# A change to a kernel

A Trainium2 kernel in raw Bass. Each change is traced through the code before it is run; then its result is given, and at the end why.

## The inputs

From the reference program:

~~~python
D_MODEL = 1024
BATCH = 1
SEQ = 512
DEPTH = 1
MIX_WIDTH = D_MODEL
HEAD_DIM = 64
ATT_WIDTH = MIX_WIDTH // 2
ATT_HEADS = ATT_WIDTH // HEAD_DIM
IDX_HEADS = 4
IDX_DIM = HEAD_DIM
TOPK_MAX = 256
Q_BLOCK = 128
ROPE_THETA = 10000.0
INDEXER_SCALE = (IDX_HEADS ** -0.5) * (IDX_DIM ** -0.5)
SSD_WIDTH = MIX_WIDTH - ATT_WIDTH
SSD_HEAD_DIM = 64
SSD_HEADS = SSD_WIDTH // SSD_HEAD_DIM
SSD_GROUPS = 2
D_STATE = 64
CONV_WIDTH = 4
CONV_CH = SSD_WIDTH + 2 * SSD_GROUPS * D_STATE
CHUNK = 128
N_GROUPS_MOE = 4
EXPERTS_PER_GROUP = 4
N_EXPERTS = N_GROUPS_MOE * EXPERTS_PER_GROUP
TOP_K_IN_GROUP = 2
EXPERT_FF = 256
ALPHA = (2 * DEPTH) ** 0.25
BETA = (8 * DEPTH) ** -0.25
LN_EPS = 1e-5
IN_SPLIT_SIZES = (ATT_WIDTH, HEAD_DIM, HEAD_DIM, IDX_HEADS * IDX_DIM, IDX_DIM, IDX_HEADS, SSD_WIDTH, CONV_CH, SSD_HEADS)
IN_WIDTH = sum(IN_SPLIT_SIZES)
IN_SPLIT_POINTS = tuple(int(v) for v in np.cumsum(IN_SPLIT_SIZES)[:-1])
BLOCK = 128
EPS = 1e-6
MLA_HEADS = 8
MLA_NOPE = 64
def setup_inputs(seed=0):
    out = dict(first_inputs(seed))
    for name, value in second_inputs(seed + 1).items():
        if name != "x":
            out[name + "_2"] = value
    return out
def setup_inputs(seed=0):
    import zlib
    import numpy as np
    out = dict(_drawn_inputs(seed))
    spreads = {}
    factors = {'conv_b': 2.947,
     'b_route_group': 4.511,
     'b_route_expert': 4.594,
     'norm_attn_2': 4.921,
     'b_gate_2': 14.94,
     'norm_ckv_2': 3.734,
     'q_norm_mla_2': 5.187,
     'k_norm_mla_2': 4.442,
     'q_norm_dil_2': 4.383,
     'k_norm_dil_2': 5.154,
     'b_router_group_2': 19.601,
     'b_router_expert_2': 30.57,
     'norm_ffn_2': 6.447}
    for name, (base, spread) in spreads.items():
        noise = np.random.default_rng([zlib.crc32(name.encode()), seed]).standard_normal(out[name].shape)
        drawn = base * np.exp(spread * noise) if base else spread * noise
        out[name] = jnp.asarray(drawn.astype(out[name].dtype))
    for name, factor in factors.items():
        out[name] = (out[name] * factor).astype(out[name].dtype)
    return out
~~~

## The kernel

This version passes the check below. Parts that the changes do not touch are left out, as marked.

~~~python
from contextlib import ExitStack, nullcontext
import numpy as np
import concourse.bass as bass
from concourse import mybir
F32 = mybir.dt.float32
BF16 = mybir.dt.bfloat16
F32R = mybir.dt.float32r
I32 = mybir.dt.int32
U32 = mybir.dt.uint32
ALU = mybir.AluOpType
ACT = mybir.ActivationFunctionType
AX = mybir.AxisListType.X
P = 128
SEQ = 512
TT = SEQ // P
DM = 1024
KD = DM // P
HD = 64
# ... lines 19 to 28 left out
MLA_D = 96
# ... lines 30 to 39 left out
VECS = [("dt_bias", 8), ("a_log", 8), ("d_skip", 8), ("ssd_norm_w", 512), ("ln1_g", DM), ("ln1_b", DM),
# ... lines 41 to 65 left out
def constants():
# ... lines 67 to 73 left out
    rot = np.zeros((P, P))
# ... lines 75 to 82 left out
    c["cos"] = np.tile(np.cos(ang).T, (4, 1))
    c["sin"] = np.tile(np.sin(ang).T, (4, 1))
# ... lines 85 to 102 left out
    def __init__(self, eng, sem, start=0):
        self.eng, self.sem, self.n = eng, sem, start
# ... lines 105 to 108 left out
class Core:
# ... lines 110 to 118 left out
    def sem(self, name):
        self.uid += 1
        sem = self.held.enter_context(self.nc.semaphore(f"{name}_{self.uid}"))
        self.held_sems.append(sem)
        return sem
# ... lines 124 to 132 left out
    def sb(self, ctx, name, shape, dt=F32):
        return ctx.enter_context(self.nc.sbuf_tensor(name, shape, dt))
    def ps(self, ctx, name, shape=(P, 512), dt=F32):
        return ctx.enter_context(self.nc.psum_tensor(name, list(shape), dt))
    def turned_rows(self, ctx, name):
        self.rows_held = ctx.enter_context(ExitStack())
        self.xh, self.xl = (self.sb(self.rows_held, f"{name}_{x}", [P, KD, SEQ], F32R) for x in ("hi", "lo"))
    def weight_buffers(self, ctx, name):
        self.w = self.sb(ctx, f"{name}_w", [P, 2, KD, 512])
        self.w_ring = [self.sb(ctx, f"{name}_w_{x}", [P, 4, 512], F32R) for x in ("hi", "lo")]
# ... lines 143 to 149 left out
    def c(self, name):
        a, w = CONST_AT[name]
        return self.consts[:, a:a + w]
# ... lines 153 to 158 left out
def bc(ap, axis, n):
    shape = list(ap.shape)
    shape.insert(axis, n)
    return ap.unsqueeze(axis).broadcast_to(shape)
# ... lines 163 to 170 left out
def transpose_split(k, name, src, dst, blocks):
    nc = k.nc
    with ExitStack() as s:
        bank = [k.ps(s, f"{name}_bank{i}") for i in range(4)]
        turned, hi_ready, lo_ready = (k.sem(f"{name}_{n}") for n in ("turned", "hi", "lo"))
        with nc.Block() as block:
# ... lines 177 to 186 left out
            def _(act):
                for b in range(blocks):
                    act.wait_ge(turned, b + 1)
                    hi, lo = dst(b)
                    act.activation(hi, bank[b % 4][0:hi.shape[0], :], ACT.Copy).then_inc(hi_ready, 1)
            @block.vector
            def _(dve):
                for b in range(blocks):
                    hi, lo = dst(b)
# ... lines 196 to 198 left out
def transpose_tiles(k, name, src, dst, blocks):
    nc = k.nc
    with ExitStack() as s:
        bank = k.ps(s, f"{name}_bank", (P, 4, 512))
        turned = k.sem(f"{name}_turned")
        copied = [k.sem(f"{name}_copied_{e}") for e in ("vector", "scalar")]
# ... lines 205 to 244 left out
def project1(k, ctx):
    nc, d = k.nc, k.d
    NB = ROPE_BLOCKS + CONV_BLOCKS + 1
    with ExitStack() as s:
# ... lines 249 to 256 left out
        turned = [k.ps(s, f"proj_rot{i}") for i in range(2)]
# ... lines 258 to 372 left out
                    dve.tensor_tensor(part[:, 0, :], raw[:, r % 2, :], k.c("cos"), ALU.mult).then_inc(dve_step, 1)
                    dve.wait_ge(rot_done, r + 1)
                    dve.tensor_tensor(part[:, 1, :], turned[r % 2][:], k.c("sin"), ALU.mult).then_inc(dve_step, 1)
# ... lines 376 to 394 left out
def select_keys(k, ctx):
# ... lines 396 to 403 left out
    with ExitStack() as s1:
        relu = k.sb(s1, "relu", [P, 4, SEQ])
        iw = k.sb(s1, "iw", [P, TT, IDX_HEADS])
        bank = [k.ps(s1, f"idx_bank{i}") for i in range(4)]
# ... lines 408 to 410 left out
        with nc.Block() as block:
            @block.tensor
            def _(pe):
                for u, (tt, h) in enumerate(units):
                    if u >= 4:
                        pe.wait_ge(relued, u - 3)
                    lo = HD * (h % 2)
# ... lines 418 to 452 left out
        for tt in tiles:
            ins = dve.max(best[:, tt], scores[tt][:])
        step(ins)
        for tt in tiles:
# ... lines 457 to 463 left out
        for tt in tiles[:-1]:
# ... lines 465 to 471 left out
def attention(k, name, units, out, group=8, stats=None, sync=None, aside=None, fill=lambda st: 0):
# ... lines 473 to 477 left out
    with ExitStack() as s:
# ... lines 479 to 490 left out
        scores, maxed, probs_ready, turned, pT_ready, summed, out_free, rden_ready = (
            k.sem(f"{name}_{x}") for x in ("scores", "maxed", "probs", "turned", "pT", "summed", "outfree", "rden"))
        with nc.Block() as block:
# ... lines 494 to 535 left out
            def _(act):
                for j, u in enumerate(units):
# ... lines 538 to 541 left out
                    act.activation(probs[:, j % NP, 0:w], sbank[j % NS][:, 0:w], ACT.Exp, bias=nmax(j),
                                   accum_out=den(j)).then_inc(probs_ready, 1)
# ... lines 544 to 570 left out
def state_space(k, ctx):
# ... lines 572 to 575 left out
    with ExitStack() as s:
        bank = k.ps(s, "xs_bank", (P, 4, 512))
        turned, copied = k.sem("xs_turned"), [k.sem("xs_copied_v"), k.sem("xs_copied_s")]
# ... lines 579 to 601 left out
    with ExitStack() as s2:
# ... lines 603 to 605 left out
        X = k.sb(s2, "ssd_x", [P, 2, 512])
# ... lines 607 to 691 left out
                    pool.tensor_tensor(At[:, u % 2], bc(k.c("after"), 1, 4), bc(A[:, c, 4 * g:4 * g + 4], 2, P),
                                       ALU.mult).then_inc(at_ready, 1)
# ... lines 694 to 804 left out
def layer_norm(k, name, x, g, b, stats, prefetch=None):
    nc = k.nc
    with ExitStack() as s:
# ... lines 808 to 811 left out
        vec_in, var_ready, sd_ready, step_d = (k.sem(f"{name}_{n}") for n in ("vecin", "var", "sd", "step"))
        with nc.Block() as block:
# ... lines 814 to 835 left out
            def _(act):
                act.wait_ge(var_ready, 1)
                act.activation(sd[:, 1, :], sd[:, 0, :], ACT.Sqrt).then_inc(sd_ready, 1)
def rms_rows(k, name, x, out, gain, width=DM, eps=EPS, then=(), prefetch=None):
    nc = k.nc
    with ExitStack() as s:
        vec = k.sb(s, f"{name}_gain", [P, width])
        sq = k.sb(s, f"{name}_sq", [P, 2, width])
        m = k.sb(s, f"{name}_ms", [P, 4, TT])
        vec_in, summed, sd_ready, ms_ready, step_d = (k.sem(f"{name}_{n}") for n in ("vecin", "sum", "sd", "ms", "step"))
        with nc.Block() as block:
            @block.sync
            def _(sp):
                sp.dma_start(vec[:], k.vec(gain)).then_inc(vec_in, 16)
# ... lines 850 to 854 left out
            def _(act):
                for tt in range(TT):
                    act.activation(sq[:, tt % 2, :], x(tt), ACT.Square, accum_out=m[:, 0, tt:tt + 1]).then_inc(summed, 1)
                    act.wait_ge(summed, tt + 1)
                act.wait_ge(ms_ready, 1)
                act.activation(m[:, 2, :], m[:, 1, :], ACT.Sqrt).then_inc(sd_ready, 1)
            @block.vector
            def _(dve):
                step = Chain(dve, step_d)
                dve.wait_ge(summed, TT)
# ... lines 865 to 867 left out
                dve.wait_ge(vec_in, 16)
                for tt in range(TT):
                    step(dve.scalar_tensor_tensor(out(tt), x(tt), m[:, 3, tt:tt + 1], vec[:], ALU.mult, ALU.mult))
def head_rms(k, ctx, name, count, head, then=None):
    H, D = head(0)[0].shape[2:]
    sq = k.sb(ctx, f"{name}_sq", [P, 2, H, D])
    ms, root, total = (k.sb(ctx, f"{name}_{n}", [P, TT, H]) for n in ("ms", "root", "total"))
# ... lines 875 to 882 left out
    def last(dve, step, i):
        x, gain, _ = head(i)
        step(dve.reciprocal(total[:], root[:]))
        for tt in range(TT):
# ... lines 887 to 891 left out
def project(k, name, lhsT, chunks, evac, ahead=0, then=(), after=None, turn=None, aside=None, aside_act=None):
    nc = k.nc
    n = len(chunks)
    RING = 4
# ... lines 896 to 900 left out
    NBANK = 6 if turns else 8
    with ExitStack() as s:
        banks = [k.ps(s, f"{name}_bank{i}") for i in range(NBANK)]
        tbanks = [k.ps(s, f"{name}_tbank{i}") for i in range(8 - NBANK)]
        finished, turned, turn_out, first_done, middle_done = (
            k.sem(f"{name}_{x}") for x in ("finished", "turned", "turn_out", "first", "middle"))
        afters, first, middle, last = after or (0, None, None, None)
        hi_ready, lo_ready, piece_done, done, free, step_d = (
            k.sem(f"{name}_{x}") for x in ("hi", "lo", "piece", "done", "free", "step"))
        with nc.Block() as block:
# ... lines 911 to 922 left out
            def take_turned(act, j):
                for b in turned_after(j):
                    act.wait_ge(turned, b + 1)
                    o = turn_dst(b // 4, b % 4)
                    act.activation(o, tbanks[b % 2][0:o.shape[0], :], ACT.Copy).then_inc(turn_out, 1)
            @block.scalar
            def _(act):
                for i in range(n):
                    slot, round_ = (q0 + i) % 2, (q0 + i) // 2
                    act.wait_ge(k.w_in[slot], 16 * (round_ + 1))
                    for c in range(kd):
                        j = i * kd + c
                        if j >= RING:
                            take_turned(act, j - RING)
                            act.wait_ge(piece_done, j - RING + 1)
# ... lines 938 to 942 left out
                        act.activation(wh[:, j % RING, 0:width[i]], k.w[:, slot, c, 0:width[i]],
                                       ACT.Copy).then_inc(hi_ready, 1)
# ... lines 945 to 958 left out
            def _(pe):
                for i in range(n):
                    for c in range(kd):
                        j = i * kd + c
                        pe.wait_ge(lo_ready, j + 1)
                        for tt in range(TT):
                            u = i * TT + tt
                            if c == 0 and u >= NBANK:
                                pe.wait_ge(free, u - NBANK + 1)
# ... lines 968 to 970 left out
                            if c < kd - 1 and tt == TT - 1:
                                ins.then_inc(piece_done, 1)
                            elif c == kd - 1 and tt < TT - 1:
                                ins.then_inc(done, 1)
                        if c == kd - 1:
                            ins.then_inc(piece_done, 1)
                        for b in turned_after(j):
                            pe.wait_ge(finished, i)
                            if b >= 2:
                                pe.wait_ge(turn_out, b - 1)
# ... lines 981 to 983 left out
                            ins.then_inc(turned, 1)
            @block.vector
            def _(dve):
# ... lines 987 to 989 left out
                for i in range(n):
                    for tt in range(TT):
                        if tt < TT - 1:
                            dve.wait_ge(done, i * (TT - 1) + tt + 1)
                        else:
                            dve.wait_ge(piece_done, kd * (i + 1))
                        evac(dve, step, i, tt, banks[(i * TT + tt) % NBANK]).then_inc(free, 1)
                        dve.wait_ge(free, i * TT + tt + 1)
                    if i < afters:
                        if first:
                            first(dve, step, i).then_inc(first_done, 1)
                        else:
                            dve.sem_inc(first_done, 1)
                        if last:
                            dve.wait_ge(middle_done, i + 1)
                            last(dve, step, i)
                            dve.sem_inc(finished, 1)
# ... lines 1007 to 1021 left out
def route(k, name, E, G, S, router, ctx, rows, x_store, late=None):
# ... lines 1023 to 1030 left out
    with ExitStack() as s:
        wr, bv, in_ready = router
        wrh, wrl = (k.sb(s, f"{name}_wr{x}", [P, KD, W], F32R) for x in ("hi", "lo"))
# ... lines 1034 to 1041 left out
        OH = k.sb(s, f"{name}_oh", [P, 2, TT, G, PG])
        picked = k.sb(s, f"{name}_picked", [P, 2, TT, E])
        M = k.sb(s, f"{name}_m", [P, TT, E])
        extra, cum, base, zero, counts = (k.sb(s, f"{name}_{n}", [P, E]) for n in ("extra", "cum", "base", "zero",
# ... lines 1046 to 1057 left out
        (logits_done, step_d, diff_ready, exp_ready, m_ready, rank_done, oh_ready, tok_done) = (
            k.sem(f"{name}_{n}") for n in ("logits", "step", "diff", "exp", "mready", "rank", "oh", "tok"))
        with nc.Block() as block:
# ... lines 1061 to 1069 left out
            def _(pe):
# ... lines 1071 to 1082 left out
                flat = M[:].rearrange("p t e -> p (t e)")
                pe.matmul(totals[:, 0:TT * E], k.c("ones"), flat, start=True, stop=True)
                pe.matmul(rbank[:, 0:TT * E], k.c("before"), flat, start=True, stop=True).then_inc(rank_done, 1)
# ... lines 1086 to 1098 left out
            def _(act):
                act.wait_ge(logits_done, 1)
                act.activation(lT[:], lbank[0:W, :], ACT.Copy).then_inc(lT_ready, 1)
# ... lines 1102 to 1106 left out
            def _(dve):
# ... lines 1108 to 1125 left out
                dve.tensor_tensor(g_diff[:], gl, bc(group_max[:], 2, G), ALU.subtract).then_inc(diff_ready, 1)
# ... lines 1127 to 1134 left out
                flat = OH[:].rearrange("p i t g e -> p i t (g e)")
                dve.tensor_tensor(M[:], flat[:, 0], flat[:, 1], ALU.add).then_inc(m_ready, 1)
# ... lines 1137 to 1148 left out
                total = totals[:, 0:TT * E].rearrange("p (t e) -> p t e", t=TT)
# ... lines 1150 to 1194 left out
        self.eng, self.used = eng, used
    def __call__(self, t):
        return self.eng.If(self.used > t)
def experts(k, name, E, S, x_in, rows, w_gu, w_dn, out_rows, weights, tail):
# ... lines 1199 to 1201 left out
    with ExitStack() as s:
# ... lines 1203 to 1207 left out
        hTh, hTl = ([k.sb(s, f"{name}_hT_{x}{i}", [P, 2 * S], F32R) for i in range(2)] for x in ("hi", "lo"))
# ... lines 1209 to 1243 left out
        with nc.Block() as block:
# ... lines 1245 to 1265 left out
            def _(pool):
                used = pool.value_load(k.used[0:1, 0:1], min_val=E, max_val=NT)
                pool.wait_ge(k.rows_stored, 16 * TT)
                def tile(i, b, more):
# ... lines 1270 to 1274 left out
                    pool.sem_inc(idx_seen, 1)
# ... lines 1276 to 1280 left out
                pool.sem_inc(tail.stored, 1)
                tail.gather(pool)
            @block.tensor
            def _(pe):
                used = pe.value_load(k.used[0:1, 0:1], min_val=E, max_val=NT)
                def turn_x(t, b, n):
# ... lines 1287 to 1289 left out
                    pe.sem_inc(x_seen, 1)
# ... lines 1291 to 1294 left out
                def half(t, b, bank, n, signal):
# ... lines 1296 to 1370 left out
            def _(act):
                used = act.value_load(k.used[0:1, 0:1], min_val=E, max_val=NT)
                def copy_x(t, b):
# ... lines 1374 to 1376 left out
                    act.activation(xT[b % 2][:, XH:2 * XH], xbank[1][:, 0:XH], ACT.Copy).then_inc(xT_s, 1)
                def take_y(i, b):
# ... lines 1379 to 1382 left out
                    act.activation(y[b % 2][:, 512:1024], ybank[0:S, 512:1024], ACT.Copy).then_inc(y_s, 1)
# ... lines 1384 to 1386 left out
                def tile(i, b, more):
# ... lines 1388 to 1397 left out
                    act.activation(w2_part(k.xh, b, 0), w2[b][:].rearrange("p (q n) -> p q n", q=4),
                                   ACT.Copy).then_inc(w2_hi, 1)
# ... lines 1400 to 1408 left out
def experts_moving(k, name, E, S, x_in, rows, w_gu, w_dn, out_rows, weights, tail):
# ... lines 1410 to 1413 left out
    GROUPS = P // S
# ... lines 1415 to 1417 left out
    with ExitStack() as s:
# ... lines 1419 to 1464 left out
        with nc.Block() as block:
# ... lines 1466 to 1488 left out
            def _(pool):
                used = pool.value_load(k.used[0:1, 0:1], min_val=E, max_val=NT)
                pool.wait_ge(k.rows_stored, 16 * TT)
                def tile(i, b, more):
# ... lines 1493 to 1497 left out
                    pool.sem_inc(idx_seen, 1)
# ... lines 1499 to 1503 left out
                pool.sem_inc(tail.stored, 1)
                tail.gather(pool)
            @block.tensor
            def _(pe):
                used = pe.value_load(k.used[0:1, 0:1], min_val=E, max_val=NT)
                def turn_x(t, b, n):
# ... lines 1510 to 1512 left out
                    pe.sem_inc(x_seen, 1)
# ... lines 1514 to 1531 left out
                def down(t, b, i):
# ... lines 1533 to 1539 left out
                    for m in range(2):
                        bank = ybank[b % 2] if GROUPS == 2 else ybank[m]
# ... lines 1542 to 1597 left out
            def _(act):
                used = act.value_load(k.used[0:1, 0:1], min_val=E, max_val=NT)
                def copy_x(t, b):
# ... lines 1601 to 1603 left out
                    act.activation(xT[b % 2][:, XH:2 * XH], xbank[1][:, 0:XH], ACT.Copy).then_inc(xT_s, 1)
                def take_y(i, b):
# ... lines 1606 to 1609 left out
                    act.activation(y[b % 2][:, 0:512], ybank[b % 2 if GROUPS == 2 else 0][0:U, :],
                                   ACT.Copy).then_inc(y_s, 1)
# ... lines 1612 to 1634 left out
class Combine:
# ... lines 1636 to 1639 left out
        self.stored, self.scaled, self.used, self.step_d, self.out_done = (
            k.sem(f"{name}_{n}") for n in ("stored", "scaled", "used", "step", "outd"))
# ... lines 1642 to 1651 left out
    def scale_all(self, act):
        for tt in range(TT):
            act.activation(self.x[:, tt, :], self.x[:, tt, :], ACT.Copy, scale=self.scale).then_inc(self.scaled, 1)
    def add(self, dve):
        step, x = Chain(dve, self.step_d), self.x
        for tt in range(TT):
# ... lines 1658 to 1665 left out
            if self.stats is not None:
                for half in range(2):
                    step(row_stats(dve, self.stats[:, tt], x[:, tt, :], half))
    def store_all(self, sp):
        for tt in range(TT):
# ... lines 1671 to 1673 left out
def copy_evac(dst):
    def evac(dve, step, i, tt, bank):
        o = dst(i, tt)
        return dve.tensor_copy(o, bank[:, 0:o.shape[-1]])
# ... lines 1678 to 1682 left out
def angles(k, dve, step, pi32, pos, work, cos, sin):
    two_pi = [6.28125, 0.0019340515136718750, 1.2554228305816650e-06]
    two_pi.append(float(2 * np.pi - np.sum(np.array(two_pi, np.float64))))
    MAGIC = 12582912.0
    EDGE = 3.1415925
    ang, turns, over = work
    step(dve.tensor_copy(pos[:], pi32[:]))
    step(dve.tensor_tensor(ang[:], bc(pos[:], 2, 16), bc(k.c("freq"), 1, TT), ALU.mult))
    step(dve.tensor_scalar(turns[:], ang[:], 1.0 / (2 * np.pi), MAGIC, ALU.mult, ALU.add))
    step(dve.tensor_scalar(turns[:], turns[:], -MAGIC, None, ALU.add))
    for i, part in enumerate(two_pi):
        step(dve.scalar_tensor_tensor(sin[:], turns[:], -part, sin[:] if i else ang[:], ALU.mult, ALU.add))
    step(dve.tensor_scalar(cos[:], sin[:], float(np.pi / 2), None, ALU.add))
    step(dve.tensor_scalar(over[:], cos[:], float(np.pi), -2 * float(np.pi), ALU.is_gt, ALU.mult))
    step(dve.tensor_tensor(cos[:], cos[:], over[:], ALU.add))
    step(dve.tensor_scalar(cos[:], cos[:], EDGE, -EDGE, ALU.min, ALU.max))
    return dve.tensor_scalar(sin[:], sin[:], EDGE, -EDGE, ALU.min, ALU.max)
def latent_projections(k, v, qT, kT):
    nc, d = k.nc, k.d
    RING, NBANK = 4, 6
    chunks = mla_chunks(d)
    CKV, Q0, U0, U1, Q1 = range(5)
    kd, width = [c.shape[1] for c in chunks], [c.shape[2] for c in chunks]
    base = [sum(kd[:i]) for i in range(6)]
    first_chunk = k.chunks_loaded - 2
    wh, wl = k.w_ring
    with ExitStack() as s:
        gains = k.sb(s, "mla_gains", [P, 2 * MLA_D])
        ckv_gain = k.sb(s, "ckv_gain", [P, 256])
        ck = k.sb(s, "ckv_nat", [P, TT, 288])
        q = k.sb(s, "q_nat", [P, TT, 8, MLA_D])
        kf = k.sb(s, "k_nat", [P, TT, 8, MLA_D])
        ckvT = [k.sb(s, f"ckvT_{x}", [P, 2, SEQ], F32R) for x in ("hi", "lo")]
# ... lines 1716 to 1735 stand in the diff
            if b < 12:
                return lambda tt: kf[:, tt, b - 4, :], kT[:, b - 4, :]
            return lambda tt: q[:, tt, b - 8, :], qT[:, b - 8, :]
        with nc.Block() as block:
            @block.sync
            def _(sp):
                sp.dma_start(pi32[:], d["positions"]).then_inc(vec_in, 16)
                sp.dma_start(ckv_gain[:], k.vec("norm_ckv")).then_inc(vec_in, 16)
                at = VEC_AT["q_norm_mla"][0]
                sp.dma_start(gains[:], d["vecs"][:, at:at + 2 * MLA_D]).then_inc(vec_in, 16)
                for i, chunk in list(enumerate(chunks + dil_chunks(d, 0)[0:2]))[2:]:
                    sp.wait_ge(lo_ready, base[i - 1])
                    k.load_chunk(sp, chunk)
            @block.tensor
            def _(pe):
                def turn(b):
                    src, _ = source(b)
                    if b >= 2:
                        pe.wait_ge(turn_out, b - 1)
                    for tt in range(TT):
                        ins = pe.transpose(tbanks[b % 2][0:MLA_D, tt * P:(tt + 1) * P], src(tt), k.c("ident"))
# ... lines 1757 to 1768 stand in the diff
                        j = base[i] + c
                        pe.wait_ge(lo_ready, j + 1)
                        for tt in range(TT):
# ... lines 1772 to 1777 stand in the diff
                                               c == 0, c == kd[i] - 1)
                            if c < kd[i] - 1 and tt == TT - 1:
                                ins.then_inc(piece_done, 1)
                            elif c == kd[i] - 1 and tt < TT - 1:
# ... lines 1782 to 1793 stand in the diff
                    turn(b)
            @block.gpsimd
            def _(pool):
                for i in range(5):
                    for c in range(kd[i]):
                        j = base[i] + c
                        pool.wait_ge(hi_ready, j + 1)
                        pool.tensor_tensor(wl[:, j % RING, 0:width[i]], k.w[:, (first_chunk + i) % 2, c, 0:width[i]],
                                           wh[:, j % RING, 0:width[i]].bitcast(F32), ALU.subtract).then_inc(lo_ready, 1)
            @block.scalar
            def _(act):
                def pieces(i, a, b):
                    slot, round_ = (first_chunk + i) % 2, (first_chunk + i) // 2
                    if a == 0:
                        act.wait_ge(k.w_in[slot], 16 * (round_ + 1))
                    for c in range(a, b):
                        j = base[i] + c
                        if j >= RING:
                            act.wait_ge(piece_done, j - RING + 1)
                        act.activation(wh[:, j % RING, 0:width[i]], k.w[:, slot, c, 0:width[i]],
                                       ACT.Copy).then_inc(hi_ready, 1)
                def take_turned(a, b):
# ... lines 1816 to 1915 stand in the diff
                    ins = dve.scalar_tensor_tensor(ck[:, tt, 0:256], ck[:, tt, 0:256], ckv_m[:, 3, tt:tt + 1], ckv_gain[:],
                                                   ALU.mult, ALU.mult)
# ... lines 1918 to 1944 stand in the diff
    k.o_mla = k.sb(ctx, "o_mla", [P, TT, 512])
    with ExitStack() as s:
        v = k.sb(s, "mla_v", [P, TT, 512])
        qT, kT = (k.sb(s, n, [MLA_D, 8, SEQ]) for n in ("mla_qT", "mla_kT"))
        latent_projections(k, v, qT, kT)
        units = []
        order = (3, 2, 1, 0)
        for tt in order:
            w = (tt + 1) * P
            for h in range(8):
                units.append(dict(q=qT[:, h, tt * P:w], keys=kT[:, h, 0:w],
                                  masks=[(k.cb("ident_b"), k.cb("causal_b"), tt * P, w)],
                                  values=[v[:, b, h * HD:(h + 1) * HD] for b in range(tt + 1)]))
        attention(k, "mlaatt", units, lambda g: k.o_mla[:, order[g], :].rearrange("p (h d) -> p h d", h=8))
DIL_ORDER = (1, 2, 0)
FOLD = 4
def dil_chunks(d, turn):
    if turn == len(DIL):
        return columns(d["w_gates"], 512)
    return [columns(d["w_dil"], 512)[3 * i + DIL_ORDER[turn]] for i in range(3)]
def dilated_attention(k, ctx):
    nc, d = k.nc, k.d
    k.o_dil = k.sb(ctx, "o_dil", [P, TT, 512])
    NG, NU = len(DIL), TT * 8
    with ExitStack() as s:
        o_raw = k.sb(s, "o_raw", [P, NG, TT, 528])
        folded_out, folded_in = k.sem("folded_out"), k.sem("folded_in")
        k.o_raw, k.folded_in = o_raw, folded_in
        gains = k.sb(s, "dil_gains", [P, 2 * NG * HD])
        gains_in = k.sem("dil_gains_in")
        with nc.Block() as block:
            @block.sync
            def _(sp):
                a = VEC_AT["q_norm_dil"][0]
                sp.dma_start(gains[:], k.d["vecs"][:, a:a + 2 * NG * HD]).then_inc(gains_in, 16)
# ... lines 1980 to 1983 left out
        for turn, g in enumerate(DIL_ORDER):
            fold = DIL[g][1] > 1
            with ExitStack() as s1:
# ... lines 1987 to 1992 left out
                def head(i):
                    return (nat[:, i].rearrange("p t (h e) -> p t h e", h=8),
                            gains[:, (i * NG + g) * HD:(i * NG + g + 1) * HD], HD ** -0.5 if i == 0 else 1.0)
                project(k, f"dil{g}", lhs, dil_chunks(d, turn), copy_evac(lambda i, tt: nat[:, i, tt, :]), ahead=2,
                        then=dil_chunks(d, turn + 1)[0:2], after=head_rms(k, s1, f"dilnorm{g}", 2, head),
                        turn=(2, lambda i, tt, b: nat[:, i, tt, b * P:(b + 1) * P], lambda i, b: qkT[:, 4 * i + b, :]))
                units = []
                for tt in range(TT):
                    lo = tt if fold else max(0, tt - 1)
                    for h in range(8):
                        r = slice(HD * (h % 2), HD * (h % 2) + HD)
                        if fold:
                            masks = [(slope4[:, h, :], dfold[:, g - 1, :], 0, P)]
                        else:
                            masks = [(slope[:, h, :], dlo[:, 2 * P - (tt + 1 - lo) * P:], 0, (tt + 1 - lo) * P)]
                        units.append(dict(q=qkT[r, h // 2, tt * P:(tt + 1) * P],
                                          keys=qkT[r, 4 + h // 2, lo * P:(tt + 1) * P], masks=masks,
                                          values=[nat[:, 2, b, h * HD:(h + 1) * HD] for b in range(lo, tt + 1)]))
# ... lines 2011 to 2023 left out
def merged_branches(k, ctx):
    nc = k.nc
    NG = len(DIL)
# ... lines 2027 to 2029 left out
    least, total, inv = (k.sb(ctx, f"merge_{n}", [P, TT, 8]) for n in ("least", "total", "inv"))
# ... lines 2031 to 2051 left out
        for tt in range(TT):
# ... lines 2053 to 2061 left out
def second_block(k):
# ... lines 2063 to 2071 left out
    with ExitStack() as s:
# ... lines 2073 to 2075 left out
        oT = [k.sb(s, f"oT_{x}", [P, 8, SEQ], F32R) for x in ("hi", "lo")]
        gates = k.sb(s, "gates", [P, 2, TT, DM])
        with ExitStack() as s1:
# ... lines 2079 to 2085 left out
            def half(i):
# ... lines 2087 to 2137 left out
def first_block(k):
    nc, d = k.nc, k.d
    with ExitStack() as s:
# ... lines 2141 to 2150 left out
        for tt in order:
# ... lines 2152 to 2164 left out
        def blank_slots(sp, out_free):
            first = min(E1 * S1, E2 * S2)
            spare = d["slots"][first:, :].rearrange("(n p) (a f) -> n p a f", p=P, f=256)
            for i in range(spare.shape[0]):
                sp.dma_start(spare[i], bc(k.blank[:], 1, DM // 256)).then_inc(blank_out, 16)
# ... lines 2170 to 2195 left out
def lay_out(a):
# ... lines 2197 to 2214 left out
    def expert(wg, wu, wd, groups=1):
        E = wg.shape[0]
# ... lines 2217 to 2226 left out
    flat = np.concatenate([np.asarray(v[n]).reshape(-1) for n, _ in VECS])
# ... lines 2228 to 2253 left out
~~~

## The check

Each version is built for the chip and then run in the instruction-level simulator with its race detector on. The run must end, and the outputs must be finite and agree with the reference within bounds. A version can fail by a data race, a semaphore race, a deadlock, NaN or inf, wrong values, a read of memory that it has not written, or a refusal by the build. The simulator fills memory that was never written with NaN and refuses most reads of bytes that still belong to an earlier tile.

## Change 1, to the kernel above

~~~diff
--- before.py
+++ after.py
@@ -1716,20 +1716,26 @@
         cos, sin = k.sb(s, "cos2", [P, TT, 16]), k.sb(s, "sin2", [P, TT, 16])
         pi32, pos = k.sb(s, "pos_i", [P, TT], I32), k.sb(s, "pos_f", [P, TT])
         work = [k.sb(s, f"angle{i}", [P, TT, 16]) for i in range(3)]
-        sq = k.sb(s, "mla_sq", [P, 2, 8, MLA_D])
-        rot = [k.o_mla[:, i, :].rearrange("p (t h e) -> p t h e", t=TT, h=8) for i in range(4)]
-        sq_q = sq[:].rearrange("p a h e -> p (a h e)").rearrange("p (t h e) -> p t h e", t=TT, h=4)
+        sq = k.sb(s, "mla_sq", [P, TT, 4, MLA_D])
+        rot = [k.o_mla[:, i, 0:TT * 4 * 16].rearrange("p (t h e) -> p t h e", t=TT, h=4) for i in range(4)]
+        key_rot = [k.o_mla[:, i, 0:TT * 16].rearrange("p (t e) -> p t e", t=TT) for i in range(4)]
         ckv_m = k.sb(s, "ckv_ms", [P, 4, TT])
+        rope = k.sb(s, "key_rope", [P, TT, 32])
+        rope_sq, rope_ss = k.sb(s, "key_rope_sq", [P, TT, 32]), k.sb(s, "key_rope_ss", [P, TT])
         head_m = k.sb(s, "head_ms", [P, 4, TT, 8])
         banks = [k.ps(s, f"mla_bank{i}") for i in range(NBANK)]
         tbanks = [k.ps(s, f"mla_tbank{i}") for i in range(2)]
+        names = ("hi", "lo", "piece", "done", "free", "vec_in", "angles", "tables", "ckv_ms", "ckv_root", "ckv_ready",
+                 "ckv_turned", "ckv_hi", "ckv_lo", "squared", "summed", "copied", "q_ms", "q_root", "q_ready", "k_ms",
+                 "k_root", "k_ready", "turned", "turn_out", "step")
         (hi_ready, lo_ready, piece_done, done, free, vec_in, angles_ready, tables_ready, ckv_ms, ckv_root, ckv_ready,
-         ckv_turned, ckv_hi, ckv_lo, q_ms, q_root, q_ready, k_built, k_squared, k_summed, k_ms, k_root, k_ready, turned, turn_out,
-         step_d) = (
-            k.sem(f"mla_{x}") for x in ("hi", "lo", "piece", "done", "free", "vec_in", "angles", "tables", "ckv_ms",
-                                        "ckv_root", "ckv_ready", "ckv_turned", "ckv_hi", "ckv_lo", "q_ms", "q_root",
-                                        "q_ready", "k_built", "k_squared", "k_summed", "k_ms", "k_root", "k_ready", "turned",
-                                        "turn_out", "step"))
+         ckv_turned, ckv_hi, ckv_lo, squared, summed, copied, q_ms, q_root, q_ready, k_ms,
+         k_root, k_ready, turned, turn_out, step_d) = (k.sem(f"mla_{x}") for x in names)
+        def wait_unit(eng, i, tt):
+            if tt < TT - 1:
+                eng.wait_ge(done, i * (TT - 1) + tt + 1)
+            else:
+                eng.wait_ge(piece_done, base[i + 1])
         def source(b):
             if b < 4:
                 return lambda tt: q[:, tt, b, :], qT[:, b, :]
@@ -1757,12 +1763,6 @@
                     ins.then_inc(turned, 1)
                 for i in range(5):
                     if i == U0:
-                        pe.wait_ge(ckv_ready, 1)
-                        for b in range(2):
-                            for tt in range(TT):
-                                ins = pe.transpose(tbanks[b][:, tt * P:(tt + 1) * P], ck[:, tt, b * P:(b + 1) * P],
-                                                   k.c("ident"))
-                            ins.then_inc(ckv_turned, 1)
                         pe.wait_ge(ckv_lo, 2)
                     x = ckvT if i in (U0, U1) else (k.xh, k.xl)
                     for c in range(kd[i]):
@@ -1772,6 +1772,9 @@
                             u = i * TT + tt
                             if c == 0 and u >= NBANK:
                                 pe.wait_ge(free, u - NBANK + 1)
+                                pe.wait_ge(squared, u - NBANK + 1)
+                                if (u - NBANK) // TT in (U0, U1):
+                                    pe.wait_ge(copied, u - NBANK - U0 * TT + 1)
                             ins = three_passes(pe, banks[u % NBANK][:, 0:width[i]],
                                                tuple(t[:, c, tt * P:(tt + 1) * P] for t in x),
                                                (wh[:, j % RING, 0:width[i]], wl[:, j % RING, 0:width[i]]),
@@ -1782,12 +1785,25 @@
                                 ins.then_inc(done, 1)
                         if c == kd[i] - 1:
                             ins.then_inc(piece_done, 1)
-                        if i == Q1 and c in (4, 5):
+                        if i == Q0 and c == 6:
+                            pe.wait_ge(ckv_ready, 1)
+                            for b in range(2):
+                                for tt in range(TT):
+                                    ins = pe.transpose(tbanks[b][:, tt * P:(tt + 1) * P], ck[:, tt, b * P:(b + 1) * P],
+                                                       k.c("ident"))
+                                ins.then_inc(ckv_turned, 1)
+                        if i == Q1 and c == 4:
                             pe.wait_ge(q_ready, 1)
-                            turn(2 * (c - 4))
-                            turn(2 * (c - 4) + 1)
-                pe.wait_ge(k_ready, 1)
-                for b in range(4, 12):
+                            turn(0)
+                            turn(1)
+                        if i == Q1 and c == 5:
+                            turn(2)
+                            turn(3)
+                        if i == Q1 and c == 6:
+                            pe.wait_ge(k_ready, 1)
+                            for b in range(4, 8):
+                                turn(b)
+                for b in range(8, 12):
                     turn(b)
                 pe.wait_ge(q_ready, 2)
                 for b in range(12, 16):
@@ -1816,100 +1832,117 @@
                     for t in range(a, b):
                         act.wait_ge(turned, t + 1)
                         act.activation(source(t)[1], tbanks[t % 2][0:MLA_D, :], ACT.Copy).then_inc(turn_out, 1)
-                def square_k(tt):
-                    if tt >= 2:
-                        act.wait_ge(k_summed, tt - 1)
-                    act.activation(sq[:, tt % 2], kf[:, tt], ACT.Square).then_inc(k_squared, 1)
+                def squares(i):
+                    n = 64 if i in (U0, U1) else MLA_D
+                    for tt in range(TT):
+                        bank = banks[(i * TT + tt) % NBANK]
+                        wait_unit(act, i, tt)
+                        if i == CKV:
+                            act.activation(sq[:, tt].rearrange("p h e -> p (h e)")[:, 0:256], bank[:, 0:256], ACT.Square,
+                                           accum_out=ckv_m[:, 0, tt:tt + 1]).then_inc(squared, 1)
+                            continue
+                        if i == Q0:
+                            act.wait_ge(squared, tt + 1)
+                        else:
+                            act.wait_ge(summed, (i - Q0 - 1) * TT + tt + 1)
+                        x = bank[:, 0:512 if i in (U0, U1) else 384].rearrange("p (h e) -> p h e", h=4)
+                        act.activation(sq[:, tt, :, 0:n], x[:, :, 0:n], ACT.Square).then_inc(squared, 1)
+                        if i in (U0, U1):
+                            h = 4 * (i - U0)
+                            act.activation(v[:, tt, h * HD:(h + 4) * HD].rearrange("p (h e) -> p h e", h=4),
+                                           x[:, :, 64:128], ACT.Copy).then_inc(copied, 1)
+                def root_q(half):
+                    act.wait_ge(q_ms, half + 1)
+                    act.activation(head_m[:, 2, :, 0:4], head_m[:, 1, :, 0:4], ACT.Sqrt).then_inc(q_root, 1)
                 pieces(CKV, 0, 6)
                 act.wait_ge(angles_ready, 1)
                 act.activation(cos[:], cos[:], ACT.Sin).then_inc(tables_ready, 1)
                 act.activation(sin[:], sin[:], ACT.Sin).then_inc(tables_ready, 1)
                 pieces(CKV, 6, 8)
-                pieces(Q0, 0, 7)
+                pieces(Q0, 0, 3)
+                squares(CKV)
+                pieces(Q0, 3, 5)
                 act.wait_ge(ckv_ms, 1)
                 act.activation(ckv_m[:, 2], ckv_m[:, 1], ACT.Sqrt).then_inc(ckv_root, 1)
-                pieces(Q0, 7, 8)
+                pieces(Q0, 5, 8)
                 pieces(U0, 0, 2)
-                pieces(U1, 0, 2)
                 for b in range(2):
                     act.wait_ge(ckv_turned, b + 1)
                     act.activation(ckvT[0][:, b], tbanks[b][:], ACT.Copy).then_inc(ckv_hi, 1)
-                pieces(Q1, 0, 1)
-                act.wait_ge(q_ms, 1)
-                act.activation(head_m[:, 2, :, 0:4], head_m[:, 1, :, 0:4], ACT.Sqrt).then_inc(q_root, 1)
-                pieces(Q1, 1, 6)
-                act.wait_ge(k_built, 1)
-                square_k(0)
-                square_k(1)
-                pieces(Q1, 6, 7)
-                square_k(2)
-                square_k(3)
-                pieces(Q1, 7, 8)
-                take_turned(0, 4)
+                pieces(U1, 0, 1)
+                squares(Q0)
+                pieces(U1, 1, 2)
+                root_q(0)
+                pieces(Q1, 0, 2)
+                squares(U0)
+                pieces(Q1, 2, 4)
+                squares(U1)
+                pieces(Q1, 4, 5)
                 act.wait_ge(k_ms, 1)
                 act.activation(head_m[:, 2], head_m[:, 1], ACT.Sqrt).then_inc(k_root, 1)
-                take_turned(4, 10)
-                act.wait_ge(q_ms, 2)
-                act.activation(head_m[:, 2, :, 0:4], head_m[:, 1, :, 0:4], ACT.Sqrt).then_inc(q_root, 1)
+                pieces(Q1, 5, 8)
+                take_turned(0, 8)
+                squares(Q1)
+                take_turned(8, 10)
+                root_q(1)
                 take_turned(10, 16)
             @block.vector
             def _(dve):
                 step = Chain(dve, step_d)
                 def evict(i):
                     for tt in range(TT):
-                        if tt < TT - 1:
-                            dve.wait_ge(done, i * (TT - 1) + tt + 1)
-                        else:
-                            dve.wait_ge(piece_done, base[i + 1])
+                        wait_unit(dve, i, tt)
                         bank = banks[(i * TT + tt) % NBANK]
                         if i == CKV:
                             ins = dve.tensor_copy(ck[:, tt], bank[:, 0:288])
                         elif i in (Q0, Q1):
                             h = 0 if i == Q0 else 4
-                            ins = dve.tensor_copy(q[:, tt, h:h + 4].rearrange("p h e -> p (h e)"), bank[:, 0:384])
+                            ins = dve.tensor_tensor(q[:, tt, h:h + 4, :], bank[:, 0:384].rearrange("p (h e) -> p h e", h=4),
+                                                    bc(gains[:, 0:MLA_D], 1, 4), ALU.mult)
                         else:
                             h = 4 * (i - U0)
-                            both = bank[:].rearrange("p (h e) -> p h e", h=4)
-                            step(dve.tensor_copy(kf[:, tt, h:h + 4, 0:64], both[:, :, 0:64]))
-                            ins = dve.tensor_copy(v[:, tt, h * HD:(h + 4) * HD].rearrange("p (h e) -> p h e", h=4),
-                                                  both[:, :, 64:128])
+                            ins = dve.tensor_tensor(kf[:, tt, h:h + 4, 0:64],
+                                                    bank[:].rearrange("p (h e) -> p h e", h=4)[:, :, 0:64],
+                                                    bc(gains[:, MLA_D:MLA_D + 64], 1, 4), ALU.mult)
                         ins.then_inc(free, 1)
-                        dve.wait_ge(free, i * TT + tt + 1)
+                        if i != CKV:
+                            n = 64 if i in (U0, U1) else MLA_D
+                            h = 4 if i == U1 else 0
+                            dve.wait_ge(squared, i * TT + tt + 1)
+                            dve.reduce_sum(head_m[:, 0, tt, h:h + 4], sq[:, tt, :, 0:n], AX).then_inc(summed, 1)
+                    dve.wait_ge(free, (i + 1) * TT)
+                    if i != CKV:
+                        dve.wait_ge(summed, (i - Q0 + 1) * TT)
                 def mean_square(scale, heads):
                     m = head_m[:, :, :, 0:heads]
                     return dve.tensor_scalar(m[:, 1], m[:, 0], 1.0 / MLA_D / scale ** 2, EPS / scale ** 2, ALU.mult,
                                              ALU.add)
-                def scaled_and_turned(x, gain, heads):
-                    r = head_m[:, 3, :, 0:heads]
-                    step(dve.reciprocal(r, head_m[:, 2, :, 0:heads]))
-                    for tt in range(TT):
-                        step(dve.tensor_tensor(x[:, tt], x[:, tt], bc(r[:, tt], 2, MLA_D), ALU.mult))
-                        step(dve.tensor_tensor(x[:, tt], x[:, tt], bc(gain, 1, heads), ALU.mult))
-                    a, b = x[:, :, :, 64:80], x[:, :, :, 80:96]
-                    t = [o[:, :, 0:heads, :] for o in rot]
-                    C, S = bc(cos[:], 2, heads), bc(sin[:], 2, heads)
+                def rotate(t, a, b, C, S):
                     for o, y, w in zip(t, (a, b, b, a), (C, S, C, S)):
                         step(dve.tensor_tensor(o, y, w, ALU.mult))
                     step(dve.tensor_tensor(a, t[0], t[1], ALU.subtract))
-                    return dve.tensor_tensor(b, t[2], t[3], ALU.add)
-                def norm_q(half):
+                    step(dve.tensor_tensor(b, t[2], t[3], ALU.add))
+                def rotate_q(half):
                     x = q[:, :, 4 * half:4 * half + 4]
-                    step(dve.tensor_tensor(sq_q, x, x, ALU.mult))
-                    step(dve.reduce_sum(head_m[:, 0, :, 0:4], sq_q, AX))
-                    mean_square(MLA_D ** -0.5, 4).then_inc(q_ms, 1)
+                    rotate(rot, x[:, :, :, 64:80], x[:, :, :, 80:96], bc(cos[:], 2, 4), bc(sin[:], 2, 4))
                 def finish_q(half):
                     dve.wait_ge(q_root, half + 1)
-                    scaled_and_turned(q[:, :, 4 * half:4 * half + 4], gains[:, 0:MLA_D], 4).then_inc(q_ready, 1)
+                    r = head_m[:, 3, :, 0:4]
+                    step(dve.reciprocal(r, head_m[:, 2, :, 0:4]))
+                    for i in range(2):
+                        x = q[:, :, 4 * half + 2 * i:4 * half + 2 * i + 2, :]
+                        ins = dve.tensor_tensor(x, x, bc(r[:, :, 2 * i:2 * i + 2], 3, MLA_D), ALU.mult)
+                    ins.then_inc(q_ready, 1)
                     dve.wait_ge(q_ready, half + 1)
                 dve.wait_ge(vec_in, 48)
                 angles(k, dve, step, pi32, pos, work, cos, sin).then_inc(angles_ready, 1)
                 evict(CKV)
-                latent = ck[:, :, 0:256]
-                flat = sq_q.rearrange("p t h e -> p t (h e)")[:, :, 0:256]
-                step(dve.tensor_tensor(flat, latent, latent, ALU.mult))
-                step(dve.reduce_sum(ckv_m[:, 0], flat, AX))
+                dve.wait_ge(squared, TT)
                 dve.tensor_scalar(ckv_m[:, 1], ckv_m[:, 0], 1.0 / 256, EPS, ALU.mult, ALU.add).then_inc(ckv_ms, 1)
-                step(dve.tensor_copy(kf[:, :, :, 64:96], bc(ck[:, :, 256:288], 2, 8)))
+                shared = ck[:, :, 256:288]
+                step(dve.tensor_tensor(rope_sq[:], shared, shared, ALU.mult))
+                step(dve.reduce_sum(rope_ss[:], rope_sq[:], AX))
+                step(dve.tensor_tensor(rope[:], shared, bc(gains[:, MLA_D + 64:2 * MLA_D], 1, TT), ALU.mult))
                 dve.wait_ge(ckv_root, 1)
                 step(dve.reciprocal(ckv_m[:, 3], ckv_m[:, 2]))
                 for tt in range(TT):
@@ -1918,27 +1951,33 @@
                     if tt < TT - 1:
                         step(ins)
                 ins.then_inc(ckv_ready, 1)
-                evict(Q0)
+                dve.wait_ge(tables_ready, 2)
+                rotate(key_rot, rope[:, :, 0:16], rope[:, :, 16:32], cos[:], sin[:])
                 for b in range(2):
                     dve.wait_ge(ckv_hi, b + 1)
                     dve.tensor_tensor(ckvT[1][:, b], tbanks[b][:], ckvT[0][:, b].bitcast(F32),
                                       ALU.subtract).then_inc(ckv_lo, 1)
-                norm_q(0)
+                evict(Q0)
+                mean_square(MLA_D ** -0.5, 4).then_inc(q_ms, 1)
+                rotate_q(0)
                 evict(U0)
-                dve.wait_ge(tables_ready, 2)
                 finish_q(0)
                 evict(U1)
-                dve.sem_inc(k_built, 1)
-                for tt in range(TT):
-                    dve.wait_ge(k_squared, tt + 1)
-                    dve.reduce_sum(head_m[:, 0, tt], sq[:, tt % 2], AX).then_inc(k_summed, 1)
-                dve.wait_ge(k_summed, TT)
+                step(dve.tensor_tensor(head_m[:, 0], head_m[:, 0], bc(rope_ss[:], 2, 8), ALU.add))
                 mean_square(1.0, 8).then_inc(k_ms, 1)
                 dve.wait_ge(k_root, 1)
-                scaled_and_turned(kf[:], gains[:, MLA_D:], 8).then_inc(k_ready, 1)
+                step(dve.reciprocal(head_m[:, 3], head_m[:, 2]))
+                for tt in range(TT):
+                    r = head_m[:, 3, tt]
+                    step(dve.tensor_tensor(kf[:, tt, :, 0:64], kf[:, tt, :, 0:64], bc(r, 2, 64), ALU.mult))
+                    ins = dve.tensor_tensor(kf[:, tt, :, 64:96], bc(rope[:, tt], 1, 8), bc(r, 2, 32), ALU.mult)
+                    if tt < TT - 1:
+                        step(ins)
+                ins.then_inc(k_ready, 1)
                 dve.wait_ge(k_ready, 1)
                 evict(Q1)
-                norm_q(1)
+                mean_square(MLA_D ** -0.5, 4).then_inc(q_ms, 1)
+                rotate_q(1)
                 finish_q(1)
 def latent_attention(k, ctx):
     nc, d = k.nc, k.d
~~~

### Trace

1. Hunks in order.
- H1: `sq` becomes [P,4,4,96]; `rot` is 4 heads wide; new `key_rot` (in `o_mla`), `rope`, `rope_sq`, `rope_ss`; new semaphores `squared`, `summed`, `copied`; helper `wait_unit`.
- H2: the ckv transposes leave the start of U0; `pe.wait_ge(ckv_lo, 2)` stays.
- H3: bank reuse on PE also waits on `squared` and `copied`.
- H4: ckv transposes move to Q0, c == 6 (`tbanks[0..1]`); `turn(0..3)` at Q1 c = 4, 5; `turn(4..7)` at Q1 c = 6 after `k_ready`.
- H5: ACT `squares(i)` reads `banks[u % 6]` directly, writes `sq`, `ckv_m[:,0]`, `v`; ACT order rearranged; DVE `evict` multiplies by `gains` and reduces `sq`; `rotate`, `rotate_q`, `finish_q` rewritten.
- H6: DVE tail: key rope rotation, `ckv_lo` before `evict(Q0)`, new k normalisation.

2. Counts. The old loop has `pieces(CKV,6,8)`, `pieces(Q0,7,8)`, `pieces(U0,0,2)`, `pieces(U1,0,2)`, `pieces(Q1,7,8)`, so kd = 8, 8, 2, 2, 8 and base = 0, 8, 16, 18, 20, 28. Unit u = 4i + tt sits in bank u % 6. `squared` and `free` both rise once per unit in unit order. `copied` rises for u = 8..15: PE at u = 14 waits `copied >= 14-6-8+1 = 1`, at u = 19 `copied >= 6`. These match units 8 and 13, the previous owners of banks 2 and 1. TensorE writes against ACT and DVE reads are therefore ordered.

3. Who reads a finished bank? ACT in `squares`:
`wait_unit(act, i, tt)` then `act.activation(sq[:, tt]...[:, 0:256], bank[:, 0:256], ACT.Square, ...)`.
DVE in `evict`:
`wait_unit(dve, i, tt)` then `dve.tensor_copy(ck[:, tt], bank[:, 0:288])`.
Unit 0: both wait `done >= 1`, both read bank 0, all 128 partitions. Unit 3: both wait `piece_done >= 8`, both read bank 3.
Question: does a semaphore order the ACT read against the DVE read?
- ACT before `squares(CKV)`: `angles_ready` (raised before `evict(CKV)`), `w_in`, and `piece_done >= 7` in `pieces(Q0,0,3)` (j = 10). No wait on `free`.
- DVE: `dve.wait_ge(squared, TT)` stands after `evict(CKV)`, so after its four reads.
- Through PE: the `free` wait begins at u = 6, and ACT's waits (`done <= 3`, `piece_done <= 8`) are all raised by CKV matmuls, u = 0..3, which wait on no `free`.
No chain links the two reads. In the passing code only DVE read `banks`, so this pairing is new. The Trainium skill, "PSUM — Partial Sum Buffer", states that any two different engines on one bank and quadrant at once raise a collision error, a ScalarE read with a VectorE read included, whether or not the columns differ. Units 0..3 hold an unordered bank conflict, and both engines are released by the same increment.

4. Later units, same question. For Q0, ACT waits `squared >= tt+1` (already met) and DVE's `dve.wait_ge(squared, i * TT + tt + 1)` follows its own `tensor_tensor` read of the bank; it guards only the `reduce_sum`. Unit 4 in bank 4: both wait `done >= 4`, unordered. For U0, ACT waits `summed >= tt+1`, which is Q0's reduce, not unit 8's eviction. The ACT copy into `v` from `x[:, :, 64:128]` is a second unordered read. The conflict repeats on all 20 units.

5. `sq` reuse. Q0 overwrites `sq[:, tt]` after CKV's square: `act.wait_ge(squared, tt + 1)`. U0 waits `summed` 1..4, U1 5..8, Q1 9..12, each the reduce of the previous user of that slot. DVE reduces after `squared >= u+1`, with n = 64 or 96 equal to the written width. Closed by those waits.

6. `head_m`. Q0 reduces write `[:,0,tt,0:4]`; `dve.wait_ge(summed, 4)` precedes `mean_square`. `evict(U0)` rewrites `[:,0,tt,0:4]`, which `mean_square` read; the six `step` calls of `rotate_q(0)` lie between, and the body of `Chain` is left out. U1 writes `[4:8]`, so all eight heads are written before the add of `rope_ss`. The k `mean_square` writes `[:,1]` after `finish_q(0)` waited `q_root >= 1`. ACT's k root writes `[:,2]` after `k_ms`, later than the stepped reciprocal of `finish_q(0)`.

7. `finish_q`. Two multiplies on disjoint head pairs, `then_inc(q_ready, 1)` on the second only. The first carries no increment; the vector queue is strict FIFO per the same PSUM page, which supports the order, and this stays a lesser suspicion.

8. `tbanks`. ckv transposes wait `ckv_ready`; ACT copies after `ckv_turned`; DVE reads after `ckv_hi`, so these two readers are ordered. `turn(0)` comes after `pe.wait_ge(ckv_lo, 2)`. `turn(b)` waits `turn_out >= b-1`. No conflict here.

9. Deadlock.
- PE u = 6 (Q0, c = 0) needs `squared >= 1`; ACT gets there after j = 10 (`piece_done >= 7`, CKV). Met. u = 7 needs 2, met.
- `ckv_ms` needs `squared >= 4`; ACT `pieces(Q0,3,5)` needs `piece_done` 8, 9; then the root; DVE raises `ckv_ready`; PE at c = 6 needs j = 14, from `pieces(Q0,5,8)` after the root. Met.
- `pieces(U0,0,2)` needs 13, 14 (Q0 c = 4, 5). `pieces(U1,0,1)` needs 15 (c = 6). U0 u = 8..11 need `squared` 3..6, from `squares(Q0)`, which needs only Q0 finished.
- `pieces(U1,1,2)` needs 16; `root_q(0)` needs `q_ms`; `pieces(Q1,0,2)` needs 17, 18, the U0 pieces, which need `free` up to 6. U1 u = 14, 15 need `squares(U0)`, next on ACT. Met.
- `pieces(Q1,2,4)` needs 19, 20. Q1 c = 0 needs `squared` 11..14, from `squares(U1)`. `pieces(Q1,4,5)` needs 21; `k_ms` follows `evict(U1)`.
- `pieces(Q1,5,8)`: j = 25, 26, 27 need 22, 23, 24, that is c = 1, 2, 3, all before the turns. `turn(2)` at c = 5 needs `turn_out >= 1`, from `take_turned(0, 8)`, which ACT reaches unblocked. `squares(Q1)` needs c = 7, after `turn(7)` (`turn_out >= 6`). `take_turned(10,16)` follows `root_q(1)`; `q_ms = 2` needs only `evict(Q1)`.
- The sync loads wait `lo_ready >= base[i-1]`, unchanged; `hi` for those counts precedes each `w_in` wait.
No cycle.

10. Values, writers, operands. The squares come from the raw bank, gains are applied at eviction, and the per-head factor r is a scalar that commutes with the rotation. Keys: sum = 64 nope squares + `rope_ss`, divided by 96, as before. `rope` is written from `ck[:, :, 256:288]` before `rotate`; `key_rot` and `rot` are written before they are read; `rotate` follows `tables_ready >= 2`; `gains` follows `vec_in >= 48`. `kf[..., 64:96]` is written in the k loop before `k_ready`. `v` is written for heads 0..7 by ACT. Each DVE multiply has at most one PSUM input. `sq` is 6144 bytes in both versions; `rope`, `rope_sq`, `rope_ss` add 1040 bytes per partition. PSUM stays at 8 banks, and the semaphore count stays at 26.

11. Weighing. Counts, values and progress close. What stays open is step 3: ACT's square and DVE's copy of bank 0 for unit 0, ordered by nothing on any schedule, and repeated on each unit. The doubt is whether the detector reports a read against a read in one bank; the check counts PSUM bank conflicts, and the hardware rule covers this pair. The forecast is a bank conflict, first at the CKV units.

Verdict before the run: it fails with a data race (chance of passing: 20 in 100).

### Result

The version failed with a data race.

~~~text
PsumBankConflict: PSUM bank conflict (core 0): Activation READ(mla_bank0) and the earlier DVE READ(mla_bank0) both use PSUM bank 0, partitions 0-31, and nothing orders them: the earlier instruction is DVE instruction #612 and engine Activation is only synchronized with DVE instructions through #611.
Prior Instruction I-7327 : DVE TensorCopy wait:S[mla_done_154]>=1 out=[dt.float32@ckv_nat_set:[[1152, 128], [1, 288]]] in=[dt.float32@mla_bank0_set:[[512, 128], [1, 288]]]  update:S[mla_free_155]++1
Current Instruction I-7154 : ACT Activation wait:S[mla_done_154]>=1 out=[dt.float32@mla_sq_set:[[1536, 128], [1, 256]], dt.float32@ckv_ms_set:[[16, 128], [1, 1]]] in=[dt.float32@mla_bank0_set:[[512, 128], [1, 256]], 0, 1, 0] func=ActivationFunctionType.Square  update:S[mla_squared_165]++1
~~~

## Trying a fix

Step 3 found this: unit 0, `mla_bank0`. DVE #612 is `evict`'s `tensor_copy`, the Activation READ is the `Square`; both wait `done>=1`. DVE must await `squared`, and for U0/U1 `copied`, before its read, which closes step 4's units too.

~~~diff
--- before.py
+++ after.py
@@ -1893,4 +1893,7 @@
                     for tt in range(TT):
                         wait_unit(dve, i, tt)
+                        dve.wait_ge(squared, i * TT + tt + 1)
+                        if i in (U0, U1):
+                            dve.wait_ge(copied, (i - U0) * TT + tt + 1)
                         bank = banks[(i * TT + tt) % NBANK]
                         if i == CKV:
@@ -1909,5 +1912,4 @@
                             n = 64 if i in (U0, U1) else MLA_D
                             h = 4 if i == U1 else 0
-                            dve.wait_ge(squared, i * TT + tt + 1)
                             dve.reduce_sum(head_m[:, 0, tt, h:h + 4], sq[:, tt, :, 0:n], AX).then_inc(summed, 1)
                     dve.wait_ge(free, (i + 1) * TT)
~~~

ACT's reads of each unit's bank now precede DVE's, and PE's `free` wait orders the next owner's use. The risk is a deadlock, since `free` now follows `squared` and `copied`. PE already waits for both beside `free`, and every `summed` that ACT needs comes from an earlier `evict`, so no cycle appears. The counts end at 20 and 8. A second fault in the rewritten normalisation could still show. Chance of passing: 83 in 100.

The patched version passed the check.

The run bears the cause and patch out; the patched version was not run on a chip. It cures the fault: each DVE eviction now follows ACT's reads of that bank. For U0 and U1 `copied` alone should do, since ACT's in-order queue raises it after `squared` (not run). Given up is evicting a unit before ACT has read it; reading the bank beside ACT was never allowed. Another place is ACT's side: a wait on `free` before its bank reads in `squares`, in place of the patch and not beside it, since with both each engine would wait for the other.

## Why change 1 failed

The Trainium skill, "PSUM — Partial Sum Buffer", decides the case: two different engines must not access one bank and 32-partition quadrant at once, read against read included. Before the change DVE was the sole reader of `banks` in `latent_projections`, so it had no second reader to wait for. A run on a chip would be harmed when the reads overlap (not run): the page reports a collision error, status 1004, and mostly wrong data for colliding readers.

The trace in hindsight. The forecast before the first run was right, by the right cause: step 3 decides, and the message settles step 11's doubt, since read against read is reported.

Step 9 has two false attributions, harmless to its finding. "`squared` 3..6, from `squares(Q0)`": counts 3 and 4 come from `squares(CKV)`. "`squared` 11..14, from `squares(U1)`": counts 11 and 12 come from `squares(U0)`.

Step 4's repeat on all 20 units holds by the code, though the message shows unit 0 alone. Step 2 inferred `kd` from the `pieces` calls; step 6 rested on the left-out `Chain`. The patched version keeps the lines of steps 6 and 7 unchanged and passes, so neither suspicion was a fault under this check.

To carry over. When a change lets a second engine access a PSUM bank that another engine already uses, check that semaphores, directly or through a third engine, order the two wherever they share a bank and a 32-partition quadrant. A shared wait on the matmul orders each reader after TensorE, not after the other.
